# A change to a kernel

A Trainium2 kernel in raw Bass. Each change is traced through the code before it is run; then its result is given, and at the end why.

## The inputs

From the reference program:

~~~python
D_MODEL = 1024
BATCH = 1
SEQ = 512
DEPTH = 1
DEC_BATCH = 8
DEC_SEQ = 4
PAST_LEN = 2048
PAGE_SIZE = 128
D_MIX = D_MODEL
NSA_WIDTH = D_MIX // 2
GM_WIDTH = D_MIX - NSA_WIDTH
HEAD_DIM = 64
N_HEADS = NSA_WIDTH // HEAD_DIM
N_KV = 2
HPG = N_HEADS // N_KV
KV_WIDTH = N_KV * HEAD_DIM
L_BLK = 64
N_SEL = 16
WINDOW = 512
WIN_QBLK = 128
SEL_QBLK = 16
CMP_HIDDEN = 2 * HEAD_DIM
GM_DIM = 64
GM_GROUPS = GM_WIDTH // GM_DIM
CHUNK = 128
N_EGROUPS = 4
EXPERTS_PER_GROUP = 4
N_EXPERTS = N_EGROUPS * EXPERTS_PER_GROUP
TOP_K = 2
EXPERT_HIDDEN = 512
N_PROJ = NSA_WIDTH + 6 * KV_WIDTH + 3 * N_HEADS + 2 * GM_WIDTH
EPS = 1e-6
NEG_INF = -1e30
kernel_name = 'hymba_gmlp_nsa_hmoe_step'
~~~

The reference program's inputs, by name, type and shape:

~~~text
x_prompt: float32 [1, 512, 1024]
x_sample: float32 [8, 4, 1024]
cache_cmp_kv: float32 [1, 160, 128, 2, 2, 64]
cache_sel_kv: float32 [1, 160, 128, 2, 2, 64]
state_win_kv: float32 [1, 8, 512, 2, 2, 64]
page_table: int32 [8, 16]
norm1_g: float32 [1, 1024]
w_in: float32 [1, 1024, 2328]
pe_cmp: float32 [1, 2, 64, 64]
w_cmp1: float32 [1, 2, 4096, 128]
w_cmp2: float32 [1, 2, 128, 64]
gm_ln_g: float32 [1, 8, 64]
gm_ln_b: float32 [1, 8, 64]
w_spatial: float32 [1, 8, 128, 128]
b_spatial: float32 [1, 8, 128]
out_norm_g: float32 [1, 1024]
w_out: float32 [1, 1024, 1024]
norm2_g: float32 [1, 1024]
w_router_group: float32 [1, 1024, 4]
b_router_group: float32 [1, 4]
w_router_expert: float32 [1, 1024, 16]
b_router_expert: float32 [1, 16]
w_gate_e: float32 [1, 16, 1024, 512]
w_up_e: float32 [1, 16, 1024, 512]
w_down_e: float32 [1, 16, 512, 1024]
final_norm_g: float32 [1024]
~~~

## The kernel

This version passes the check below. Parts that the changes do not touch are left out, as marked.

~~~python
from contextlib import ExitStack
import numpy as np
import concourse.bass as bass
from concourse import mybir
F32 = mybir.dt.float32
I32 = mybir.dt.int32
U32 = mybir.dt.uint32
ALU = mybir.AluOpType
ACT = mybir.ActivationFunctionType
AX = mybir.AxisListType.X
P = 128
D = 1024
KD = D // P
SEQ = 512
NB, NT = 8, 4
NS = NB * NT
TOK = SEQ + NS
PT = SEQ // P
TILES = PT + 1
ROWS = [P] * PT + [NS]
H, HD, G, HPG = 8, 64, 2, 4
# ... lines 22 to 28 left out
W = 512
# ... lines 30 to 32 left out
WIN_SLOT = (4, 5, 4, 5, 5)
WIN_AT = (0, 0, 1024, 0, 0)
# ... lines 35 to 39 left out
E, EH = 16, 512
FE = EH // P
CAP = 128
# ... lines 43 to 59 left out
SLOT = 4096
# ... lines 61 to 63 left out
C_ID, C_ONE, C_TRI, C_IE = 0, 128, 256, 384
# ... lines 65 to 85 left out
def constants():
# ... lines 87 to 116 left out
    for hh in range(H):
        own = slice(64 * (hh // HPG), 64 * (hh // HPG) + 64)
# ... lines 119 to 136 left out
def hybrid_layer(nc, t, o):
    scratch_h2 = nc.dram_tensor("h2_rows", (TOK, D), F32, kind="Internal").ap()
    scratch_x3 = nc.dram_tensor("x3_rows", (TOK + CAP, D), F32, kind="Internal").ap()
    with ExitStack() as ctx:
# ... lines 141 to 143 left out
        def sem(name):
            if name not in sems:
                sems[name] = ctx.enter_context(nc.semaphore(name))
            return sems[name]
        ring = sb("ring", [P, 6, SLOT])
# ... lines 149 to 168 left out
        small = sb("small", [P, 160])
# ... lines 170 to 188 left out
        pb = [ps[:, i, :] for i in range(8)]
        ident = cst[:, C_ID:C_ID + P]
# ... lines 191 to 199 left out
        w1 = ring[:, 0:2, :].rearrange("p s (l h) -> p s l h", h=P)
        hc = work[:, 0:1024].rearrange("p (c n) -> p c n", c=2)
        xp = ring[:, 4, 0:1024].rearrange("p (i c l n) -> p c i l n", i=PT, c=2, l=32)
# ... lines 203 to 210 left out
        wss = tabs[0:NS, 2560:2816].rearrange("p (g n) -> p g n", g=GM)
        bst = tabs[:, 2816:2824]
        bss = tabs[0:NS, 2824:2832]
# ... lines 214 to 230 left out
        x2 = xr[:, :].rearrange("p (i n) -> p i n", i=TILES)
# ... lines 232 to 260 left out
        gate_slots = (ring[:, 2, :], ring[:, 4, :], xr[:, 0:SLOT])
        up_slots = (ring[:, 5, :], ring[:, 3, :], tabs[:, :])
        up_spare = (kvf[:, 0:SLOT // 2], cst[:, C_HS:C_HS + SLOT // 2])
        def up_weights(n):
            if n == 1:
                return [up_spare[k // 4][:, EH * (k % 4):EH * (k % 4) + EH] for k in range(KD)]
            whole = up_slots[n % 3] if n else ring[:, WU[0], :]
# ... lines 268 to 274 left out
        count_key = work[:, 1024:1024 + E - FIXED]
        rank = work[:, 1040:1040 + E - FIXED]
        caps = vcp[:, 0:E]
        excess = work[:, 1072:1072 + E]
        in_place = work[:, 1088:1088 + E - FIXED]
        counts = pb[6][:, E * TILES:E * TILES + E]
        def place_counts(r):
            return pb[7][:, 300:300 + E] if r == PT else pb[6][:, E * r:E * r + E]
# ... lines 283 to 294 stand in the diff
        down_slots = ([ring[:, 0, D * f:D * f + D] for f in range(FE)], [ring[:, 1, D * f:D * f + D] for f in range(FE)],
                      [work[:, D:2 * D], work[:, 2 * D:3 * D], xr[:, SLOT:SLOT + D], cst[:, C_HS:C_HS + D]])
        DOWN_LOADS = (16, 16, 16 * FE)
        token_row_i = kwT[:, :].bitcast(I32)
        last_slot = kwT[:, 0:1]
        def adds_to(n):
            return min(n, E - 2) if n < E else n - 2
        def y_to(n):
            if n in (E - 2, E - 1):
                at = LIGHT_CAP * (E - 1 - n)
                return y_last[at:at + LIGHT_CAP, :]
# ... lines 306 to 315 left out
        def expert_units(b, first, eng, last, ahead=None):
            def unit(e, half, par):
                return e, b * E + e, par, b * (E // 2) + half
# ... lines 319 to 344 left out
        def load_pages(eng, numbers, table, dst, name, part=slice(0, 256)):
            for j, page in enumerate(numbers):
                eng.dma_start(dst[:, 256 * j + part.start:256 * j + part.stop],
# ... lines 348 to 369 left out
        def _(sp):
            def load(dst, src, name):
                sp.dma_start(dst, src).then_inc(sem(name), 16)
            def w_in(nb):
                a, b = CUT[nb]
                dst = ring[:, WIN_SLOT[nb], WIN_AT[nb]:WIN_AT[nb] + KD * (b - a)].rearrange("p (k n) -> p k n", k=KD)
                load(dst, t["w_in"][:, a:b].rearrange("(k p) n -> p k n", p=P), "ring_in%d" % WIN_SLOT[nb])
            cmp_dst = ring[:, 2:4, :].rearrange("p s n -> p (s n)")
            load(vec[:, 0:KD], t["g1"], "g1_in")
            a, b = CUT[BLK_Q]
            wv = ring[:, WIN_SLOT[BLK_Q], 0:KD * (b - a)].rearrange("p (k n) -> p k n", k=KD)
# ... lines 381 to 457 left out
            def gate(e, n, par, turn):
                after(sp, "g_mm", n)
                load(ring[:, WG[par], :], slab("w_gate", e), "wg_in%d" % par)
# ... lines 461 to 463 left out
            def up(e, n, par, turn):
                after(sp, "u_mm", n)
                load(ring[:, WU[par], :], slab("w_up", e), "wu_in%d" % par)
            def up_in_turn(e, n):
                if n == 0:
                    load(ring[:, WU[0], :], slab("w_up", e), "wu_in1")
# ... lines 470 to 483 left out
            def down(e, n, par, turn):
                after(sp, "y_mm", 2 * n)
                load(ring[:, WD[par], :], slab("w_down", e), "wd_in%d" % par)
            gate_in_turn(0, 0)
            up_in_turn(0, 0)
            for n in range(FIXED):
                load(ring[:, n, :], slab("w_down", n), "wd_in%d" % n)
            sp.wait_ge(sem("osamp_mm"), 1)
            up_in_turn(1, 1)
            sp.wait_ge(sem("mix_used"), ORDER.index(PT) + 1)
            for n in range(2):
                load(gf[n], t["gf"][:, W * n:W * n + W].to_broadcast([P, W]), "vectors_in")
# ... lines 496 to 512 left out
            def down_in_turn(n):
                after(sp, "y_mm", 2 * n - 4)
                if n == E - 1:
                    for f in range(FE):
                        load(down_slots[n % 3][f], slab("w_down", placed[n])[:, D * f:D * f + D], "wd_last%d" % f)
                    return
                if n % 3 < 2:
                    load(ring[:, n % 3, :], slab("w_down", placed[n]), "wd_in%d" % (n % 3))
                    return
                for f in range(FE - 1 if n == FIXED else 0, FE):
                    if n == FIXED:
                        sp.wait_ge(sem("u_mm"), 2)
                    load(down_slots[2][f], slab("w_down", placed[n])[:, D * f:D * f + D], "wd_in2")
            for n in range(FIXED + 1, E):
                if n == E - 1:
                    down_in_turn(n - 1)
                if n == FIXED + 2:
# ... lines 530 to 532 left out
                    for f in range(FE - 1):
                        load(down_slots[2][f], slab("w_down", placed[FIXED])[:, D * f:D * f + D], "wd_in2")
                gate_in_turn(placed[n], n)
                if n > FIXED + 2:
                    up_in_turn(placed[n], n)
                if FIXED + 1 < n <= NEAR:
                    down_in_turn(n - 2)
                if NEAR <= n < E - 1:
                    down_in_turn(n - 1)
            down_in_turn(E - 1)
            sp.wait_ge(sem("flag_ready"), 1)
            more = sp.value_load(ints[0:1, 80:81], min_val=0, max_val=1)
            with sp.If(more != 0):
# ... lines 546 to 564 stand in the diff
                return nc.tensor.matmul(out, lhsT, rhs, start=start, stop=stop)
            def position_bias():
                te.wait_ge(sem("pacc_ready"), 1)
                te.wait_ge(sem("cst_in"), 16)
                te.wait_ge(sem("pe_in"), 80)
                for k in range(KD):
                    nc.tensor.transpose(pb[7][:, 128 + 32 * k:160 + 32 * k], g2w[:, P * k:P * k + P], ident[0:32, 0:32])
                for c in range(2):
                    ins = mm(pb[7][:, 500 + c:501 + c], pacc[:, c, :], ones[:, 0:1])
                ins.then_inc(sem("comp_mm"), 1)
            def compress(s, between=None):
# ... lines 576 to 586 left out
                raw = ring[:, 2:5, :].rearrange("p s n -> p (s n)")[:, 0:256 * count].rearrange(
# ... lines 588 to 608 left out
            def project(n):
# ... lines 610 to 616 left out
                wv = ring[:, WIN_SLOT[nb], WIN_AT[nb]:WIN_AT[nb] + KD * (b - a)].rearrange("p (k n) -> p k n", k=KD)
                if i == PT:
                    cols = (b - a) // 4
                    for k in range(KD):
                        for j in range(4):
                            ins = mm(bank[NS * j:NS * j + NS, 0:cols], xT[:, k, SEQ:TOK],
# ... lines 623 to 631 left out
            def turned(n):
                nb, i = divmod(n, TILES)
                rows = ROWS[i]
# ... lines 635 to 639 left out
                for m in range(turn[nb]):
# ... lines 641 to 646 left out
                    ins = nc.tensor.transpose(bank[:, 128 * m:128 * m + rows], src, ident[0:rows, 0:rows])
# ... lines 648 to 668 left out
            def importance(hf):
# ... lines 670 to 672 left out
                nc.tensor.transpose(pb[STREAM][0:32, 0:128], small[:, 96:128], ident).then_inc(sem("imp_mm"), 1)
            def window_turned(hf):
# ... lines 675 to 679 left out
                nc.tensor.transpose(pb[SMALL][0:32, 0:128], pwin[:, WIN:WINW], ident).then_inc(sem("win_turned"), 1)
# ... lines 681 to 691 left out
            def selected_turned(hf, m):
# ... lines 693 to 698 left out
                if m == 3:
                    nc.tensor.transpose(pb[SMALL][0:32, 0:128], psel[:, PAST:SELW], ident).then_inc(sem("sel_turned"), 1)
# ... lines 701 to 748 left out
            def compressed_turned(c):
                te.wait_ge(sem("pcp_ready"), c + 1)
                nc.tensor.transpose(pb[7][:, 128:256], xc, ident).then_inc(sem("pct_mm"), 1)
# ... lines 752 to 991 left out
            def second_rows_here(n):
                te.wait_ge(sem("in_slot"), TILES + 1)
                mm(pb[5 - n], second_here, h2[0][:, W * n:W * n + W], False, True).then_inc(sem("slot_mm"), 1)
# ... lines 995 to 1106 left out
            def down(e, n, par, turn, cap=CAP, in_turn=False):
# ... lines 1108 to 1116 left out
                for c in range(2):
                    for f in range(FE):
                        ins = mm(pb[4 + 2 * par + c][0:cap, :], he[par][:, f, 0:cap], wv[f][:, W * c:W * c + W], f == 0, f == FE - 1)
                    ins.then_inc(sem("y_mm"), 1)
# ... lines 1121 to 1146 left out
            def light_turned(n):
                te.wait_ge(sem("hl_ready"), split_before(n) + 1)
                after(te, "y_out0", n - 1)
                after(te, "y_out1", n - 1)
                for c in range(2):
                    ins = nc.tensor.transpose(pb[5 + 2 * (n % 2)][:, P * c:P * c + P], h_light[:, P * c:P * c + P], ident)
                ins.then_inc(sem("hl_turned"), 1)
            def light_down(n):
# ... lines 1155 to 1160 left out
                for f in range(FE):
# ... lines 1162 to 1164 left out
                    for d in range(2):
                        ins = mm(pb[4 + 2 * (n % 2)][64 * d:64 * d + 64, :], hT_light[:, P * c + 64 * q:P * c + 64 * q + LIGHT_CAP],
                                 wv[f][:, W * d:W * d + W], f == 0, f == FE - 1)
                        if f == FE - 1:
                            ins.then_inc(sem("y_mm"), 1)
# ... lines 1170 to 1200 left out
            def middle_down(n):
# ... lines 1202 to 1209 left out
                ins.then_inc(sem("y_mm"), 1)
# ... lines 1211 to 1214 left out
                ins.then_inc(sem("y_mm"), 1)
# ... lines 1216 to 1234 left out
            def tiny_turned(n):
# ... lines 1236 to 1238 left out
                nc.tensor.transpose(pb[5 + 2 * (n % 2)][:, 0:P], h_tiny, ident).then_inc(sem("hl_turned"), 1)
            def tiny_down(n):
# ... lines 1241 to 1243 left out
                for f in range(FE):
                    for d in range(4):
                        ins = mm(pb[4 + 2 * (n % 2)][32 * d:32 * d + TINY_CAP, 0:256], hT_tiny[:, 32 * f:32 * f + TINY_CAP],
                                 wv[f][:, 256 * d:256 * d + 256], f == 0, f == FE - 1)
                        if f == FE - 1 and d % 2:
                            ins.then_inc(sem("y_mm"), 1)
            def turn_of(n):
# ... lines 1251 to 1254 left out
                if n == 0:
                    for k in range(KD):
                        if k % 4 == 0:
                            te.wait_ge(sem("rt_exp"), 3 + k // 4)
                        ins = nc.tensor.transpose(pb[3][:, LIGHT_CAP * k:LIGHT_CAP * k + LIGHT_CAP],
                                                  xe[0][0:LIGHT_CAP, P * k:P * k + P], ident[0:LIGHT_CAP, 0:LIGHT_CAP])
# ... lines 1261 to 1274 left out
            def last_of(n):
                if is_tiny(n):
                    tiny_down(n)
                elif is_light(n):
                    light_down(n)
                elif is_split(n):
                    middle_down(n)
                else:
                    down(n, n, n % 2, n // 2, cap_of(n), True)
# ... lines 1284 to 1288 left out
            light_turned(0)
            first_of(1)
            turn_of(2)
            last_of(0)
            te.wait_ge(sem("flag_ready"), 1)
            for n in range(2, E - 1):
                first_of(n)
                turn_of(n + 1)
                last_of(n - 1)
                if is_tiny(n):
                    tiny_turned(n)
                elif is_light(n):
                    light_turned(n)
                elif is_split(n):
# ... lines 1303 to 1334 stand in the diff
                    for r in range(TILES):
                        tokens_in_slots(r, TILES * b)
                    weights_in_slots()
                te.wait_ge(sem("slots_ready"), 1 + 2 * PASSES)
                with te.Fori(1, PASSES) as b:
# ... lines 1340 to 1346 stand in the diff
            for k in range(KD):
                if k % (KD // 2) == 0:
                    act.wait_ge(sem("x_in%d" % (k > 0)), 16)
                A(sq[k], xT[:, k, :], ACT.Square).then_inc(sem("sq_ready"), 1)
            act.wait_ge(sem("recip"), 1)
            A(rtok, rtok, ACT.Sqrt).then_inc(sem("rstd"), 1)
            def compress(s):
                for c in range(2):
                    act.wait_ge(sem("cmp_mm"), 2 * s + c + 1)
                    bank = pb[6 + c]
                    if c == 0:
                        A(hc[:, c, P * s:P * s + P], bank[:, 0:128], ACT.Gelu_apprx_tanh,
                          bias=peb[:, c:c + 1]).then_inc(sem("hc_ready"), 1)
                        continue
                    for b in range(2):
                        at = P * s + 64 * b
                        ins = A(hc[:, c, at:at + 64].rearrange("p (g j n) -> p j g n", g=G, n=2),
                                bank[:, 64 * b:64 * b + 64].rearrange("p (j g n) -> p j g n", g=G, n=2),
                                ACT.Gelu_apprx_tanh, bias=peb[:, c:c + 1])
                    ins.then_inc(sem("hc_ready"), 1)
            def samples_projected(nb, n, bank):
# ... lines 1368 to 1372 left out
                for j in range(4):
                    r = slice(NS * j, NS * j + NS)
                    if nb >= BLK_V:
                        ins = A((vn, ug)[nb - BLK_V][0:NS, PT, P * j:P * j + P], bank[r, 0:P], ACT.Gelu_apprx_tanh,
                                scale=rtok[r, PT:TILES])
                    elif nb == BLK_Q:
                        g, h = j // 2, 2 * (j % 2)
                        ins = A(stg[0:NS, n % 2, :].rearrange("p (h g d) -> p g h d", h=HPG, g=G)[:, g, h:h + 2],
                                bank[r, 0:P].rearrange("p (h d) -> p h d", h=2), ACT.Copy, scale=rsq[r, PT:TILES])
                    elif nb == BLK_KC:
                        dst = stk[0:NS, 0, P * j:P * j + P] if j < 2 else kvn[0:NS, PT, P * (j - 2):P * (j - 1)]
                        ins = A(dst, bank[r, 0:P], ACT.Copy, scale=rtok[r, PT:TILES])
                    else:
                        keys = min(70 * j + 70, 256) - 70 * j
                        ins = A(kvn[0:NS, PT, 256 + 70 * j:256 + 70 * j + keys], bank[r, 0:keys], ACT.Copy,
                                scale=rtok[r, PT:TILES])
                        if j == 3:
                            ins = A(gates[0:NS, PT, :], bank[r, keys:70], ACT.Copy, scale=rtok[r, PT:TILES])
                ins.then_inc(sem("proj_out"), 1)
            def projected(n):
                nb, i = divmod(n, TILES)
                rows = ROWS[i]
# ... lines 1395 to 1398 left out
                elif nb >= BLK_V:
                    A((vn, ug)[nb - BLK_V][0:rows, i, :], bank[0:rows, :], ACT.Gelu_apprx_tanh, scale=rtok[0:rows, i:i + 1]).then_inc(sem("proj_out"), 1)
                elif nb == BLK_Q:
                    if i >= 2:
                        act.wait_ge(sem("turned"), i - 1)
                    for g in range(G):
                        ins = A(stg[0:rows, n % 2, :].rearrange("p (h g d) -> p g h d", h=HPG, g=G)[:, g],
                                bank[0:rows, :].rearrange("p (g h d) -> p g h d", h=HPG, g=G)[:, g],
                                ACT.Copy, scale=rsq[0:rows, i:i + 1])
                    ins.then_inc(sem("proj_out"), 1)
                elif nb == BLK_KC:
                    if i == 0:
                        act.wait_ge(sem("turned"), TILES)
                    A(stk[0:rows, i % 4, :], bank[0:rows, 0:256], ACT.Copy, scale=rtok[0:rows, i:i + 1])
                    A(kvn[0:rows, i, 0:256], bank[0:rows, 256:512], ACT.Copy, scale=rtok[0:rows, i:i + 1]).then_inc(sem("proj_out"), 1)
                else:
                    A(kvn[0:rows, i, 256:512], bank[0:rows, 0:256], ACT.Copy, scale=rtok[0:rows, i:i + 1])
                    A(gates[0:rows, i, :], bank[0:rows, 256:280], ACT.Copy, scale=rtok[0:rows, i:i + 1]).then_inc(sem("proj_out"), 1)
# ... lines 1417 to 1419 left out
            def compressed_weights(hf):
                act.wait_ge(sem("cmp_biased"), hf + 1)
                A(small[:, 96:128], small[:, 96:128], ACT.Exp, scale=-1.0, bias=small[:, 128:129],
                  accum_out=small[:, 131:132]).then_inc(sem("pc_exp"), 1)
            def window_weights(hf):
                act.wait_ge(sem("win_biased"), hf + 1)
                A(pwin, pwin, ACT.Exp, scale=-1.0, bias=small[:, 130:131],
                  accum_out=small[:, 133:134]).then_inc(sem("pw_ready"), 1)
# ... lines 1428 to 1431 left out
            def selected_weights(hf):
                act.wait_ge(sem("sel_low"), hf + 1)
                A(psel, psel, ACT.Exp, scale=-1.0, bias=small[:, 129:130],
                  accum_out=small[:, 132:133]).then_inc(sem("ps_ready"), 1)
# ... lines 1436 to 1454 left out
            def compressed_exp(c):
                act.wait_ge(sem("pcx_ready"), c + 1)
                A(xc, xc, ACT.Exp, scale=-1.0).then_inc(sem("pce_ready"), 1)
# ... lines 1458 to 1461 left out
            def exponentials(s):
# ... lines 1463 to 1468 left out
                for h in hs:
                    for g in range(G):
# ... lines 1471 to 1473 left out
                        A(v, v, ACT.Exp, scale=-1.0, bias=rt[:, 160 + u % 32:161 + u % 32],
                          accum_out=rt[:, total:total + 1]).then_inc(sem("probs"), 1)
# ... lines 1476 to 1502 left out
            A(gates[:, :, :], gates[:, :, :], ACT.Exp, scale=-1.0).then_inc(sem("gate_exp"), 1)
# ... lines 1504 to 1507 left out
            A(lst, lst, ACT.Sqrt).then_inc(sem("rstd"), 1)
            compress(3)
            for c in range(2):
                A(hp[:, c, :].rearrange("p (g i b) -> p i g b", g=G, i=PT),
                  pb[6 + c][:, 128:144].rearrange("p (i g b) -> p i g b", g=G, i=PT), ACT.Gelu_apprx_tanh,
                  bias=peb[:, c:c + 1]).then_inc(sem("hc_ready"), 1)
# ... lines 1514 to 1530 left out
            def gated_square(i):
                after(act, "mix_sq", i)
                A(vcp[0:ROWS[i], :], ug[0:ROWS[i], i, :], ACT.Square,
                  accum_out=rt[0:ROWS[i], 362 + i:363 + i]).then_inc(sem("mix_sq"), 1)
            def mix_square(i, junk):
                act.wait_ge(sem("mix_sq"), TILES + ORDER.index(i))
                A(junk, ov[0:ROWS[i], i, :], ACT.Square, accum_out=rt[0:ROWS[i], 367 + i:368 + i]).then_inc(sem("mix_sq"), 1)
            def mix_root(part, count):
                act.wait_ge(sem("recip"), count)
                A(part, part, ACT.Sqrt).then_inc(sem("rstd"), 1)
            def mixed(r):
# ... lines 1542 to 1545 left out
                for k in range(KD):
                    A(mixT[r % 2][:, k, 0:rows], pb[k // 4][:, P * (k % 4):P * (k % 4) + rows],
                      ACT.Copy, scale=vec[:, KD + k:KD + k + 1]).then_inc(sem("mixT_ready"), 1)
            def square_of(r, n):
# ... lines 1550 to 1552 left out
                A(work[0:ROWS[i], 2560:3072], x2[0:ROWS[i], i, W * n:W * n + W], ACT.Square,
                  accum_out=small[0:ROWS[i], 16 + 2 * i + n:17 + 2 * i + n]).then_inc(sem("x2_sq"), 1)
            def root_of(r):
                i = ORDER[r]
                act.wait_ge(sem("recip"), 5 + r)
                A(small[:, 48 + i:49 + i], small[:, 48 + i:49 + i], ACT.Sqrt).then_inc(sem("rstd"), 1)
            def normed(r):
                i = ORDER[r]
                rows = ROWS[i]
                act.wait_ge(sem("rstd"), 5 + r)
# ... lines 1563 to 1565 left out
            def rows_cleared():
                act.wait_ge(sem("mix_used"), TILES)
                for n in range(2):
                    A(xe[n].rearrange("p (c n) -> p c n", c=KD), ident[:, None, :].to_broadcast([P, KD, P]), ACT.Copy, scale=0.0).then_inc(sem("osamp_out"), 1)
# ... lines 1570 to 1599 left out
            nc.scalar.copy(ov[0:NS, PT, :], pb[3][0:NS, :]).then_inc(sem("osamp_out"), 1)
# ... lines 1601 to 1624 left out
            A(early_found, pb[1][0:CAP, 0:2], ACT.Copy, bias=EMPTY).then_inc(sem("osamp_out"), 1)
# ... lines 1626 to 1632 left out
            for n in range(2):
                nc.scalar.copy(xe[0][0:LIGHT_CAP, W * n:W * n + W], pb[0][LIGHT_CAP * n:LIGHT_CAP * n + LIGHT_CAP, :]
                               ).then_inc(sem("rt_exp"), 1)
            act.wait_ge(sem("slot_mm"), 3)
            nc.scalar.copy(xe[1][:, 0:W], pb[5]).then_inc(sem("rt_exp"), 1)
            def rows_out(n):
# ... lines 1639 to 1642 left out
                for c in range(4):
                    ins = A(xeT[par][:, c, 0:cap], pb[0][:, P * c:P * c + cap], ACT.Copy, scale=g2c[:, c:c + 1])
# ... lines 1645 to 1660 left out
            def y_out(n):
                act.wait_ge(sem("y_mm"), 2 * n + 1)
# ... lines 1663 to 1666 left out
                if cap == TINY_CAP:
                    for d in range(2):
                        ins = A(ye[par][0:TINY_CAP, 256 * d:256 * d + 256], pb[4 + 2 * par][32 * d:32 * d + TINY_CAP, 0:256],
                                ACT.Copy, scale=slot_w_low[32 * d:32 * d + TINY_CAP, n:n + 1])
                    ins.then_inc(sem("y_out0"), 1)
                    return
                if cap == MIDDLE_CAP:
                    A(ye[par][0:64, 0:512], pb[4 + 2 * par][0:64, :], ACT.Copy, scale=slot_w[0:64, n:n + 1])
                    act.wait_ge(sem("y_mm"), 2 * n + 2)
                    for d in range(2):
                        ins = A(ye[par][64:MIDDLE_CAP, 256 * d:256 * d + 256], pb[5 + 2 * par][32 * d:32 * d + MIDDLE_CAP - 64, 0:256],
                                ACT.Copy, scale=slot_w_rest[32 * d:32 * d + MIDDLE_CAP - 64, n:n + 1])
                    ins.then_inc(sem("y_out0"), 1)
                    return
                A(y_to(n)[:, 0:512], pb[4 + 2 * par][0:cap, :], ACT.Copy, scale=slot_w[0:cap, n:n + 1]).then_inc(sem("y_out0"), 1)
            def experts(b):
                if b:
                    rows_out(E * b)
                for n in range(E * b, E * b + E - 1):
                    silu(n)
                    rows_out(n + 1)
                    if n == 1:
                        act.wait_ge(sem("slots_ready"), 3)
                    if n > E * b:
                        y_out(n - 1)
                y_out(E * b + E - 2)
                silu(E * b + E - 1)
            experts(0)
            act.wait_ge(sem("flag_ready"), 1)
            more = act.value_load(ints[0:1, 80:81], min_val=0, max_val=1)
# ... lines 1697 to 1717 stand in the diff
                act.wait_ge(sem("slots_ready"), 1 + 2 * PASSES)
                for b in range(1, PASSES):
                    experts(b)
                    y_out(E * b + E - 1)
                squares_and_roots()
        @block.vector
        def _(dve):
            V = nc.vector
            chain = [0]
            def link(ins):
                chain[0] += 1
                ins.then_inc(sem("dve_step"), 1)
                dve.wait_ge(sem("dve_step"), chain[0])
# ... lines 1731 to 1742 left out
            link(V.tensor_scalar(rtok, pb[6][:, 0:TILES], 1.0 / D, EPS, ALU.mult, ALU.add))
            V.reciprocal(rtok, rtok).then_inc(sem("recip"), 1)
            dve.wait_ge(sem("rstd"), 1)
# ... lines 1746 to 1758 left out
            def turned(t):
                nb, i = divmod(t + BLK_Q * TILES, TILES)
                rows = ROWS[i]
                dve.wait_ge(sem("turned"), t + 1)
                bank = pb[4 + t % 2]
                if nb == BLK_Q:
                    ins = V.tensor_tensor(qT[:, :, i * P:i * P + rows],
                                          bank[:, :].rearrange("p (h n) -> p h n", h=HPG)[:, :, 0:rows],
                                          cst[:, C_QF:C_QF + HPG][:, :, None].to_broadcast([P, HPG, rows]), ALU.mult)
# ... lines 1768 to 1779 left out
                if t == TILES - 1:
                    dve.wait_ge(sem("turn_out"), TILES)
                    for g in range(G):
                        ins = V.tensor_tensor(
                            qbd[64 * g:64 * g + 64, :, 16 * g:16 * g + 16].rearrange("p b (h n) -> p b h n", h=HPG),
                            qT[64 * g:64 * g + 64, :, SEQ:TOK].rearrange("p h (b n) -> p b h n", b=NB),
                            cst[64 * g:64 * g + 64, C_QI:C_QI + HPG][:, None, :, None].to_broadcast([64, NB, HPG, NT]), ALU.mult)
# ... lines 1787 to 1800 left out
            V.tensor_tensor(wst, wst, cst[:, C_TRI:C_TRI + P][:, None, :].to_broadcast([P, GM, P]), ALU.mult
# ... lines 1802 to 1818 left out
            dve.wait_ge(sem("rstd"), 2)
# ... lines 1820 to 1891 left out
            def selected_scores(hf, m):
# ... lines 1893 to 1897 left out
                if m == 3:
                    dve.wait_ge(sem("sel_biased"), 4 * hf + 4)
                    V.tensor_reduce(ms, lows, AX, ALU.min).then_inc(sem("sel_low"), 1)
# ... lines 1901 to 1925 left out
            def bias(s):
# ... lines 1927 to 2027 left out
            for v in range(LAST + 6):
# ... lines 2029 to 2037 left out
                if v == LAST:
                    dve.wait_ge(sem("rstd"), 3)
# ... lines 2040 to 2047 left out
            dve.wait_ge(sem("rstd"), 4)
# ... lines 2049 to 2063 left out
            def routing_prepared():
                dve.wait_ge(sem("vectors_in"), 32)
# ... lines 2066 to 2095 left out
            def norm_of(r):
                i = ORDER[r]
                dve.wait_ge(sem("x2_sq"), 2 * r + 2)
                rs = small[:, 48 + i:49 + i]
                link(V.tensor_tensor(rs, small[:, 16 + 2 * i:17 + 2 * i], small[:, 17 + 2 * i:18 + 2 * i], ALU.add))
                link(V.tensor_scalar(rs, rs, 1.0 / D, EPS, ALU.mult, ALU.add))
                V.reciprocal(rs, rs).then_inc(sem("recip"), 1)
# ... lines 2103 to 2112 left out
            def chosen_of(r):
# ... lines 2114 to 2116 left out
                dve.wait_ge(sem("rstd"), 5 + r)
# ... lines 2118 to 2199 left out
            def tokens_from(found, dst):
                V.tensor_scalar(dst, found, EMPTY, None, ALU.add).then_inc(sem("slots_ready"), 1)
# ... lines 2202 to 2258 left out
            def rows_out(n):
# ... lines 2260 to 2263 left out
                V.tensor_tensor(xeT[par][:, 4:8, 0:cap], pb[1][:, :].rearrange("p (k n) -> p k n", k=4)[:, :, 0:cap],
                                g2c[:, 4:8][:, :, None].to_broadcast([P, 4, cap]), ALU.mult).then_inc(sem("xt_ready"), 1)
# ... lines 2266 to 2268 left out
            V.tensor_tensor(xeT[0][:, :, 0:LIGHT_CAP], pb[3][:, :].rearrange("p (k n) -> p k n", k=KD),
                            g2c[:, :, None].to_broadcast([P, KD, LIGHT_CAP]), ALU.mult).then_inc(sem("xt_ready"), 2)
            placed(4)
            dve.wait_ge(sem("slot_mm"), 4)
            V.tensor_copy(xe[1][:, W:2 * W], pb[4]).then_inc(sem("part_out"), 1)
# ... lines 2274 to 2283 left out
            def multiplied(n):
# ... lines 2285 to 2298 left out
                after(dve, "y_mm", 2 if n == 1 else 2 * n - 2)
                V.tensor_tensor(he[par][:, :, 0:cap], sg[par][:, :, 0:cap], pb[3][:, :].rearrange("p (f n) -> p f n", f=FE)[:, :, 0:cap], ALU.mult
                                ).then_inc(sem("h_ready"), 1)
            def split_columns(n):
                dve.wait_ge(sem("hl_turned"), split_before(n) + 1)
                dve.wait_ge(sem("y_mm"), 2 * n if same_kind(n) else 2 * n - 2)
# ... lines 2305 to 2311 left out
            def y_out(n):
                dve.wait_ge(sem("y_mm"), 2 * n + 2)
# ... lines 2314 to 2337 left out
            def last_expert_rows():
# ... lines 2339 to 2343 left out
                V.tensor_scalar(rows_of_last, token_row, last_slot, None, ALU.is_equal
                                ).then_inc(sem("last_rows"), 1)
                dve.wait_ge(sem("last_rows"), 2)
            def experts(b):
# ... lines 2348 to 2352 left out
                for n in range(E * b, E * b + E - 1):
# ... lines 2354 to 2358 left out
                    if n > E * b:
                        y_out(n - 1)
                    if is_split(n):
                        split_columns(n)
                    if n == 1:
                        last_expert_rows()
                y_out(E * b + E - 2)
                multiplied(E * b + E - 1)
                if b == 0:
                    split_columns(E - 1)
            experts(0)
            more = dve.value_load(ints[0:1, 80:81], min_val=0, max_val=1)
# ... lines 2371 to 2392 stand in the diff
                        ins = V.scalar_tensor_tensor(out=x2[:, i, W * n:W * n + W], in0=pb[SUM_BANK[i] + n], scalar=rs,
# ... lines 2394 to 2416 stand in the diff
                last_norm(3)
            steps = chain[0]
            with dve.If(more == 0):
                sums_and_norms()
            chain[0] = steps
            with dve.Else():
                V.tensor_tensor(over_shift, chosen, caps[:, None, None, :].to_broadcast([P, TILES, 2, E]), ALU.mult
                                ).then_inc(sem("over_step"), 1)
                dve.wait_ge(sem("over_step"), 1)
                V.tensor_reduce(over_by, over_shift, AX, ALU.add).then_inc(sem("over_step"), 1)
# ... lines 2427 to 2439 left out
                for b in range(1, PASSES):
                    experts(b)
                    y_out(E * b + E - 1)
                sums_and_norms()
        @block.gpsimd
        def _(po):
            def store(dst, src, name, n=16):
                po.dma_start(dst, src).then_inc(sem(name), 16)
            nc.gpsimd.iota(ints[:, 20:25], pattern=[[P, TILES]], base=0, channel_multiplier=1).then_inc(sem("iota"), 1)
            cmp_dst = ring[:, 2:4, :].rearrange("p s n -> p (s n)")
# ... lines 2450 to 2453 left out
            def selected(hf, part=slice(0, 256), held=None):
                for q in (1, 3):
                    load_pages(po, held[q] if hf else page_numbers(po, PAGES * q), t["sel_pages"], ring[:, SEL_SLOT[q], :],
# ... lines 2457 to 2460 left out
            for i in range(TILES):
                po.wait_ge(sem("proj_out"), BLK_KC * TILES + i + 1)
                dst = o[2][i * P:i * P + P] if i < PT else o[3]
                po.dma_start(dst, stk[0:ROWS[i], i % 4, :]).then_inc(sem("kvc_first" if i == 0 else "kvc_out"), 16)
            half_pages(2)
            for i in range(TILES):
                rows = ROWS[i]
                dst = o[4][i * P:i * P + P] if i < PT else o[5]
                po.dma_start(dst, kvn[0:rows, i, 0:256]).then_inc(sem("kv_out"), 16)
                po.wait_ge(sem("proj_out"), BLK_KW * TILES + i + 1)
                dst = o[6][i * P:i * P + P] if i < PT else o[7]
                po.dma_start(dst, kvn[0:rows, i, 256:512]).then_inc(sem("kv_out"), 16)
# ... lines 2473 to 2476 left out
            po.dma_start(o[8], vn[0:NS, PT, :]).then_inc(sem("kv_out"), 16)
# ... lines 2478 to 2485 left out
            nc.gpsimd.tensor_tensor(psel[:, 0:PAST].rearrange("p (b l) -> p b l", b=BLKS),
                                    penalty[:, :, None].to_broadcast([P, BLKS, L]),
                                    cst[:, C_OF:C_OF + L][:, None, :].to_broadcast([P, BLKS, L]), ALU.add
# ... lines 2489 to 2491 left out
            nc.gpsimd.iota(token_row_i, pattern=[[1, TOK]], base=0, channel_multiplier=0).then_inc(sem("iota"), 1)
            def raw_rows_stored(r):
                i = ORDER[r]
                rows = ROWS[i]
                po.wait_ge(sem("x2_ready"), 2 * r + 2)
                po.dma_start(scratch_x3[i * P:i * P + rows, :], x2[0:rows, i, :]).then_inc(sem("x2_out"), 16)
            def rows_stored(r):
                i = ORDER[r]
                rows = ROWS[i]
# ... lines 2501 to 2508 left out
            po.dma_start(scratch_x3[TOK:TOK + CAP, :], xe[1][0:CAP, :]).then_inc(sem("x2_out"), 16)
# ... lines 2510 to 2621 left out
~~~

## The check

Each version is built for the chip and then run in the instruction-level simulator with its race detector on. The run must end, and the outputs must be finite and agree with the reference within bounds. A version can fail by a data race, a semaphore race, a deadlock, NaN or inf, wrong values, a read of memory that it has not written, or a refusal by the build. The simulator fills memory that was never written with NaN and refuses most reads of bytes that still belong to an earlier tile. The race detector takes semaphore waits and drains, with what follows from them, as order. Queue order serves between TensorE's matmuls and transposes, except in the row-tile case below; on another engine it does not order a compute instruction's write after an earlier compute instruction's read, whatever the distance. It also counts as data races, when nothing orders them, two engines on one PSUM bank and 32-partition quadrant, reads included; two matmuls from different row tiles of one tiling mode into one bank and quadrant; and two Pool instructions in which different Q7 cores both read or both write the same 16 partitions, the cores being counted from each operand's start partition. A wait on an engine's compute instruction covers its earlier compute instructions. Most reads of SBUF or PSUM bytes last written under another tensor's name are refused, padding included.

## Change 1, to the kernel above

~~~diff
--- before.py
+++ after.py
@@ -283,12 +283,17 @@
         over_shift = work[:, 1104:1264].rearrange("p (i k e) -> p i k e", k=2, i=TILES)
         over_by = work[:, 1264:1274]
         expert_at = ints[:, 32:32 + E - FIXED]
-        SPREAD = ((0, 0), (0, 1), (1, 0), (1, 1), (4, 0), (4, 1), (2, 0), (2, 1), (3, 0), (3, 1))
+        SPREAD = ((0, 0), (0, 1), (1, 0), (1, 1), (4, 0), (2, 0), (2, 1), (3, 0), (4, 1), (3, 1))
         SUMMED = [[SPREAD.index((i, n)) + 1 for n in range(2)] for i in range(TILES)]
         SUM_BANK = (0, 2, 4, 6, 0)
         NORM_ORDER = (0, 1, 2, 4, 3)
         NORMED = [NORM_ORDER.index(i) for i in range(TILES)]
         gf = [buf[:, PT * W:TILES * W] for buf in (ugr, vnr)]
+        pt_quarters = x2[:, PT, 0:256]
+        gf_quarters = x2[:, PT, 256:512]
+        same_row = x2[:, PT, 512:512 + P]
+        four_units = x2[:, PT, 768:768 + NS]
+        SQUARED = (0, 1, PT, 2, 3)
         y_last = tabs[:, 1024:2048]
         token_row = work[:, 0:TOK]
         rows_of_last = cst[:, C_SL:C_SL + TOK]
@@ -546,19 +551,19 @@
                 with sp.Fori(1, PASSES) as b:
                     expert_units(b, gate_up, sp, down)
             sp.wait_ge(sem("y_all"), 1)
-            for i in range(TILES):
-                if i == PT:
-                    sp.wait_ge(sem("y_mm"), 2 * E - 2)
-                load(x2[0:ROWS[i], i, :], scratch_x3[i * P:i * P + ROWS[i], :], "x3_in%d" % min(i, 3))
-            for i in NORM_ORDER[0:TILES - 1]:
+            for i in (2, 0, 1, 3):
+                load(x2[:, i, :], scratch_x3[i * P:i * P + P, :], "x3_in%d" % i)
+            sp.wait_ge(sem("y_mm"), 2 * E - 2)
+            load(pt_quarters, scratch_x3[SEQ:TOK, :].rearrange("p (q n) -> q p n", q=4), "vectors_in")
+            load(gf_quarters, t["gf"].rearrange("o (q n) -> q o n", q=4).to_broadcast([4, NS, 256]), "vectors_in")
+            for i in NORM_ORDER[0:TILES - 2]:
                 sp.wait_ge(sem("out_ready"), NORMED[i] + 1)
-                dst = o[0][i * P:(i + 1) * P, :] if i < PT else o[1]
-                sp.dma_start(dst, x2[0:ROWS[i], i, :]).then_inc(sem("stored"), 16)
+                sp.dma_start(o[0][i * P:(i + 1) * P, :], x2[:, i, :]).then_inc(sem("stored"), 16)
             i = NORM_ORDER[TILES - 1]
             for n in range(2):
                 sp.wait_ge(sem("out_ready"), TILES + n)
                 sp.dma_start(o[0][i * P:(i + 1) * P, W * n:W * n + W], x2[:, i, W * n:W * n + W]).then_inc(sem("stored"), 16)
-            sp.wait_ge(sem("stored"), 16 * (TILES + 1))
+            sp.wait_ge(sem("stored"), 16 * (TILES + 4))
         @block.tensor
         def _(te):
             def mm(out, lhsT, rhs, start=True, stop=True):
@@ -1303,32 +1308,45 @@
                     middle_turned(n)
             last_of(E - 2)
             first_of(E - 1)
-            light_turned(E - 1)
             more = te.value_load(ints[0:1, 80:81], min_val=0, max_val=1)
-            last_of(E - 1)
-            def last_expert_spread(i, n):
+            def own_rows(i, n):
+                te.wait_ge(sem("x3_in%d" % i), 16)
+                te.wait_ge(sem("y_out%d" % n), E - 1)
+                mm(pb[SUM_BANK[i] + n], ident, x2[:, i, W * n:W * n + W], True, False)
+            def last_expert_spread(i, n, has_own):
                 j = SUMMED[i][n] - 1
                 te.wait_ge(sem("last_rows"), 2)
-                te.wait_ge(sem("y_out%d" % n), E)
+                if i == PT and n == 1:
+                    te.wait_ge(sem("x3_summed"), 5)
+                    te.wait_ge(sem("x3_sq"), SQUARED.index(PT) + 1)
+                    mm(pb[SUM_BANK[0] + 1][:, 0:1], same_row, small[:, 2 * PT:2 * PT + 1]).then_inc(sem("spread_mm"), 1)
+                    return
+                for half in range(2):
+                    if i == PT or n == half:
+                        te.wait_ge(sem("y_out%d" % half), E)
                 bank = pb[SUM_BANK[i] + n]
                 if i == PT:
-                    te.wait_ge(sem("x3_summed"), SUMMED[0][n])
-                    for q in (2 * n, 2 * n + 1):
-                        ins = mm(bank[NS * (q % 2):NS * (q % 2) + NS, 0:256], rows_of_last[:, SEQ:TOK],
+                    te.wait_ge(sem("x3_summed"), SUMMED[0][0])
+                    for q in range(4):
+                        ins = mm(bank[NS * q:NS * q + NS, 0:256], rows_of_last[:, SEQ:TOK],
                                  y_last[:, 256 * q:256 * q + 256])
-                elif i in (2, 3):
-                    te.wait_ge(sem("x3_in%d" % i), 16 if i < 3 else 32)
-                    mm(bank, ident, x2[:, i, W * n:W * n + W], True, False)
-                    ins = mm(bank, rows_of_last[:, P * i:P * i + P], y_last[:, W * n:W * n + W], False, True)
                 else:
-                    ins = mm(bank, rows_of_last[:, P * i:P * i + P], y_last[:, W * n:W * n + W])
+                    onto = i == 3 or i == 2 and n == 1
+                    if onto and not has_own:
+                        own_rows(i, n)
+                    ins = mm(bank, rows_of_last[:, P * i:P * i + P], y_last[:, W * n:W * n + W], not onto, True)
                 ins.then_inc(sem("spread_mm"), 1)
-            def last_experts_spread():
+            def last_experts_spread(own):
                 for i, n in SPREAD:
-                    last_expert_spread(i, n)
+                    last_expert_spread(i, n, own and i == 2)
             with te.If(more == 0):
-                last_experts_spread()
+                light_turned(E - 1)
+                last_of(E - 1)
+                own_rows(2, 1)
+                last_experts_spread(True)
             with te.Else():
+                light_turned(E - 1)
+                last_of(E - 1)
                 te.wait_ge(sem("y_out0"), E)
                 te.wait_ge(sem("y_out1"), E)
                 for b in range(1, PASSES):
@@ -1340,7 +1358,7 @@
                     expert_units(b, gate_up, te, down, rows_turned)
                 te.wait_ge(sem("y_out0"), PASSES * E)
                 te.wait_ge(sem("y_out1"), PASSES * E)
-                last_experts_spread()
+                last_experts_spread(False)
         @block.scalar
         def _(act):
             A = nc.scalar.activation
@@ -1697,21 +1715,41 @@
             y_out(E - 1)
             def squares_and_roots():
                 A(small[:, 159:160], cst[:, C_ONE:C_ONE + 1], ACT.Sqrt)
-                def square_and_root(i):
+                def square(i):
                     if i in (2, 3):
                         act.wait_ge(sem("spread_mm"), SUMMED[i][1])
+                        if i == 2:
+                            act.wait_ge(sem("x3_summed"), 6)
                         A(ring[:, 2 + i // 4, D * (i % 4):D * (i % 4) + D].rearrange("p (n w) -> p n w", n=2),
                           ps[:, SUM_BANK[i]:SUM_BANK[i] + 2, :], ACT.Square,
                           accum_out=small[:, 2 * i:2 * i + 1]).then_inc(sem("x3_sq"), 1)
+                    elif i == PT:
+                        act.wait_ge(sem("x3_summed"), 5)
+                        A(ring[:, 3, 0:256], pt_quarters, ACT.Square, accum_out=small[:, 2 * i:2 * i + 1]
+                          ).then_inc(sem("x3_sq"), 1)
                     else:
-                        act.wait_ge(sem("x3_summed"), SUMMED[i][1] if i < 2 else 6)
-                        A(ring[0:ROWS[i], 2 + i // 4, D * (i % 4):D * (i % 4) + D], x2[0:ROWS[i], i, :], ACT.Square,
-                          accum_out=small[0:ROWS[i], 2 * i:2 * i + 1]).then_inc(sem("x3_sq"), 1)
-                    act.wait_ge(sem("x3_sq"), NORMED[i] + 1)
-                    A(small[:, 32 + i:33 + i], small[:, 2 * i:2 * i + 1], ACT.Sqrt, bias=small[:, 16:17], scale=1.0 / D
-                      ).then_inc(sem("rstd"), 1)
-                for i in NORM_ORDER:
-                    square_and_root(i)
+                        act.wait_ge(sem("x3_summed"), SUMMED[i][1])
+                        A(ring[:, 2, D * i:D * i + D], x2[:, i, :], ACT.Square,
+                          accum_out=small[:, 2 * i:2 * i + 1]).then_inc(sem("x3_sq"), 1)
+                def root(i):
+                    act.wait_ge(sem("x3_sq"), SQUARED.index(i) + 1)
+                    if i == PT:
+                        act.wait_ge(sem("spread_mm"), SUMMED[PT][1])
+                    A(small[:, 32 + i:33 + i], pb[SUM_BANK[0] + 1][:, 0:1] if i == PT else small[:, 2 * i:2 * i + 1], ACT.Sqrt,
+                      bias=small[:, 16:17], scale=1.0 / D).then_inc(sem("rstd"), 1)
+                square(0)
+                root(0)
+                square(1)
+                root(1)
+                square(PT)
+                square(2)
+                root(2)
+                root(PT)
+                square(3)
+                root(3)
+                act.wait_ge(sem("out_ready"), NORMED[PT] + 1)
+                for q in range(4):
+                    act.dma_start(o[1][:, 256 * q:256 * q + 256], pt_quarters[NS * q:NS * q + NS, :]).then_inc(sem("stored"), 16)
             with act.If(more == 0):
                 squares_and_roots()
             with act.Else():
@@ -2371,22 +2409,21 @@
             y_out(E - 1)
             def summed(i, n):
                 j = SUMMED[i][n]
-                if n == 0:
-                    dve.wait_ge(sem("x3_in%d" % min(i, 3)), 16 if i < 3 else 32)
+                if i == PT:
+                    dve.wait_ge(sem("vectors_in"), 16 * (5 + 2))
+                elif n == 0:
+                    dve.wait_ge(sem("x3_in%d" % i), 16)
                 dve.wait_ge(sem("spread_mm"), j)
                 bank = pb[SUM_BANK[i] + n]
                 if i == PT:
-                    for q in (2 * n, 2 * n + 1):
-                        v = x2[0:NS, PT, 256 * q:256 * q + 256]
-                        ins = V.tensor_tensor(v, bank[NS * (q % 2):NS * (q % 2) + NS, 0:256], v, ALU.add)
+                    ins = V.tensor_tensor(pt_quarters, bank[:, 0:256], pt_quarters, ALU.add)
                 else:
                     v = x2[:, i, W * n:W * n + W]
-                    ins = V.tensor_tensor(v, bank, v, ALU.add)
+                    ins = V.tensor_tensor(bank if i == 2 else v, bank, v, ALU.add)
                 ins.then_inc(sem("x3_summed"), 1)
             def last_norm(i):
-                rows = ROWS[i]
                 dve.wait_ge(sem("rstd"), 5 + TILES + NORMED[i])
-                rs = small[0:rows, 32 + i:33 + i]
+                rs = small[:, 32 + i:33 + i]
                 link(V.reciprocal(small[:, 32 + i:33 + i], small[:, 32 + i:33 + i]))
                 if i in (2, 3):
                     for n in range(2):
@@ -2394,23 +2431,28 @@
                                                      in1=gf[n], op0=ALU.mult, op1=ALU.mult)
                         if i == 3 or n == 1:
                             ins.then_inc(sem("out_ready"), 1)
+                elif i == PT:
+                    V.scalar_tensor_tensor(out=pt_quarters, in0=pt_quarters, scalar=rs, in1=gf_quarters,
+                                           op0=ALU.mult, op1=ALU.mult).then_inc(sem("out_ready"), 1)
                 else:
                     for n in range(2):
-                        v = x2[0:rows, i, W * n:W * n + W]
-                        ins = V.scalar_tensor_tensor(out=v, in0=v, scalar=rs, in1=gf[n][0:rows, :],
+                        v = x2[:, i, W * n:W * n + W]
+                        ins = V.scalar_tensor_tensor(out=v, in0=v, scalar=rs, in1=gf[n],
                                                      op0=ALU.mult, op1=ALU.mult)
                     ins.then_inc(sem("out_ready"), 1)
             def sums_and_norms():
                 dve.wait_ge(sem("vectors_in"), 64)
                 link(V.memset(small[:, 0:16], 1.0))
                 link(V.memset(small[:, 16:17], EPS))
+                link(V.tensor_reduce(four_units, ident.rearrange("p (q m) -> p m q", q=4), AX, ALU.add))
+                link(V.tensor_copy(same_row.rearrange("p (q m) -> p q m", q=4), four_units[:, None, :].to_broadcast([P, 4, NS])))
                 summed(0, 0)
                 summed(0, 1)
                 summed(1, 0)
                 summed(1, 1)
                 summed(4, 0)
                 last_norm(0)
-                summed(4, 1)
+                summed(2, 0)
                 last_norm(1)
                 last_norm(2)
                 last_norm(4)
~~~

### Trace

1. The diff in order:
   - Setup: SPREAD is reordered. Views pt_quarters, gf_quarters, same_row and four_units are laid over x2[:, PT]. SQUARED is added.
   - SP: x3 loads in order 2, 0, 1, 3; two quarter loads on vectors_in; the PT store leaves; the final stored count rises.
   - TE: light_turned and last_of(E-1) move into both branches; own_rows is new; the PT spread fills bank 0 only; a one-column matmul goes to bank 1.
   - ACT: square and root are split, and four PT stores are issued here.
   - DVE: summed(2,0) writes bank 4, PT works on 128 partitions, and two helper constants are built.

2. Indices. SUMMED becomes 0:[1,2], 1:[3,4], 2:[6,7], 3:[8,10], PT:[5,9]. SUM_BANK gives banks 0/1, 2/3, 4/5, 6/7 and 0/1. NORMED is 0, 1, 2, 4, 3 for tiles 0 to 4. DVE's sums run (0,0), (0,1), (1,0), (1,1), (4,0), (2,0), so x3_summed reaches 1 to 6 and never more. The waits for 1, 2, 4, 5 and 6 agree.

3. x2[:, PT] is xr[:, 4096:5120], which down_slots[2] lends as weights. Expert 14 has 14 % 3 = 2, so TE reads it until y_mm 30. SP waits `2 * E - 2` = 30 before both quarter loads. DVE builds its constants after y_out(E - 1), which waits y_mm 32. Columns 0:256, 256:512, 512:640 and 768:800 are disjoint. That reuse closes.

4. Shapes. The PT source is scratch rows 512..543 viewed as [4, 32, 256], and the destination is [128, 256]. Element order matches: partition 32q+p receives quarter q of row p. The partition axis is only on dim 0 of the SBUF side. The gf source repeats each quarter over 32 rows; a source may repeat. Whether dma_start demands equal ranks is not settled by the printed lines, and the Trainium skill does not say; the element counts are equal.

5. vectors_in. DVE waits 32 in routing, 64 at the start of sums_and_norms, and now `16 * (5 + 2)` = 112. The two new loads give 32, so five earlier loads are needed. Only the two gf loads are visible; the others are in left-out lines. With four earlier loads 112 would never come. With five, 112 is the whole total, so that wait itself is unambiguous.
   The remaining question is the wait for 64: could the new increments help meet it while gf is still landing? SP issues them after y_all and y_mm 30, and the printed lines show no wait for 64 on vectors_in before those. If 64 was already observed earlier on a chain leading to y_all or y_mm, the wait is settled. If not, it may be a semaphore race. The deciding lines are left out. A fifth load coexisting with the passing wait for 64 does imply that something orders it, so the constant and the old wait are consistent only in that reading.

6. own_rows(2,1) writes bank 5 with start and without stop. Expert 14 has parity 0 and used banks 4/5; `y_out1` >= E - 1 = 15 covers its evacuation. Expert 15 uses banks 6/7. No later start falls in bank 5 before (2,1) adds with start False. As the PSUM page of the Trainium skill states, a write without first_mm adds where the bit is set, and the identity matmul set it. In Else has_own is False, so own_rows is issued just before. Tile 3 does this in banks 6 and 7, after PT has waited y_out0 and y_out1 >= 16.

7. PT spread: (4,0) writes bank 0 in four 32-partition quarters, all with K = 128, hence one row tile. x3_summed >= 1 says DVE has read bank 0. DVE adds [128, 256] into pt_quarters after spread_mm 5. y_last needs both halves; both y_out waits are there.

8. (2,0) fills bank 4 with start and stop. DVE writes `bank if i == 2`, an fp32 PSUM write with one PSUM input and one SBUF input, which is legal. TE is in bank 5 meanwhile. ACT square(2) waits spread_mm 7 and x3_summed 6 before reading banks 4/5. last_norm(2) follows rstd, so ACT is out.

9. (4,1): TE waits x3_summed 5 and x3_sq 3. ACT squares in order 0, 1, PT, 2, 3, matching SQUARED. same_row[p, j] is 1 where p % 32 = j % 32: four_units sums four diagonal blocks, then is copied four times, each linked. The matmul sums four quarter sums into pb[1][:, 0:1]; all 128 partitions get the row total. Bank 1 was read by summed(0,1) before x3_summed 2. root(PT) waits spread_mm 9.

10. Deadlock by hand: ACT square(PT) needs only x3_summed 5; DVE reaches (4,0) without any norm. square(2) needs sum 6, which follows last_norm(0), whose root is already issued. root(PT) needs TE's ninth step, which needs x3_sq 3, already past. square(3) needs spread_mm 10. No cycle.

11. Roots are issued 0, 1, 2, PT, 3, as NORMED says. out_ready runs 1, 2, 3, 4 for PT, then 5 and 6. SP stores tiles 0, 1, 2 at 1, 2, 3 and tile 3's halves at 5 and 6; ACT stores PT at 4. Stores: 3 + 2 + 4 = 9 = TILES + 4, so 144 is reached. x3_in3 now has one load, and the waits fell from 32 to 16.

12. Weighing: arithmetic, banks and counts close. The riskiest new access is the pair of quarter loads sharing vectors_in. The wait for 112 closes it if five loads precede; the wait for 64 then rests on an unseen order. The leading forecast is a pass, with a semaphore race as the next possibility and a hang after it.

Verdict before the run: it passes the check (chance of passing: 62 in 100).

### Result

The version deadlocked.

~~~text
DeadlockException: Deadlock detected!
simulate(): machine quiescent with 7 timeline(s) still parked — deadlock:
  The program has branches, so an instruction said to be still to come may never run.
  Core 0: DVE is stuck at I-10078 (EventSemaphore, just before kernel.py:2419): vectors_in (Sem120) is 96 and must be >= 112. Everything found on this core that adds to it has run; SP I-2544 (DMACopy, kernel.py:377) is the last in program order.
  Core 0: PE is stuck at I-6197 (EventSemaphore, just before kernel.py:570): x3_summed (Sem231) is 4 and must be >= 5. DVE I-10079 (TensorTensor, kernel.py:2419) would add 1, but comes 1 instruction after I-10078, where DVE is stuck; 7 more instructions would add to it.
  Core 0: ACT is stuck at I-7826 (Activation, kernel.py:1728): x3_summed (Sem231) is 4 and must be >= 5. DVE I-10079 (TensorTensor, kernel.py:2419) would add 1, but comes 1 instruction after I-10078, where DVE is stuck; 7 more instructions would add to it.
  Core 0: SP is stuck at I-2546 (DMACopy, kernel.py:561): out_ready (Sem153) is 0 and must be >= 1. DVE I-10084 (TensorScalarPtr, kernel.py:2440) would add 1, but comes 4 instructions after I-10078, where DVE is stuck; 11 more instructions would add to it.
  Core 0: PL is stuck at I-13382 (EventSemaphore): barrier_Pool_Activation_PE_DVE_SP_gather (Sem96) is 0 and must be >= 4. SP I-13379 (Drain, just after kernel.py:565) would add 1, but comes 6 instructions after I-2546, where SP is stuck; 3 more instructions would add to it.
~~~

## Trying a fix

Step 5's four-load case happened: DVE sticks with vectors_in at 96, wanting 112. The change's `16 * (5 + 2)` must be 96. Its wait for 64 then counts all earlier loads, so SP must observe 64 before issuing the quarter loads, lest their increments stand in.

~~~diff
--- before.py
+++ after.py
@@ -555,4 +555,5 @@
                 load(x2[:, i, :], scratch_x3[i * P:i * P + P, :], "x3_in%d" % i)
             sp.wait_ge(sem("y_mm"), 2 * E - 2)
+            sp.wait_ge(sem("vectors_in"), 64)
             load(pt_quarters, scratch_x3[SEQ:TOK, :].rearrange("p (q n) -> q p n", q=4), "vectors_in")
             load(gf_quarters, t["gf"].rearrange("o (q n) -> q o n", q=4).to_broadcast([4, NS, 256]), "vectors_in")
@@ -2411,5 +2412,5 @@
                 j = SUMMED[i][n]
                 if i == PT:
-                    dve.wait_ge(sem("vectors_in"), 16 * (5 + 2))
+                    dve.wait_ge(sem("vectors_in"), 16 * (4 + 2))
                 elif n == 0:
                     dve.wait_ge(sem("x3_in%d" % i), 16)
~~~

The total is 64 + 32 = 96, so DVE passes and PE, ACT and SP follow. SP's wait for 64 puts both new increments after the four earlier ones, which makes DVE's wait for 64 safe; those four need nothing from this point, so no cycle arises. What remains is a fault behind the deadlock, in the quarter layout, the one-column matmul or the bank reuse; each closes on paper. Chance of passing: 83 in 100.

The patched version passed the check.

The run confirms the count of 96 and shows no second fault behind the deadlock; the patched version was not run on a chip. The constant cures the fault. SP's wait for 64 was not tested alone. "SP must observe 64" is a guess at left-out lines, which may already order the earlier loads, so the wait may add more order than needed. The patch keeps all of the change and gives up a little of SP's freedom to issue early.

## Why change 1 failed

The rule is arithmetic in the code: a semaphore wait above the sum of all its increments never returns. Before the change, DVE's highest printed wait on this semaphore was 64, exactly the four loads that existed, so it could be met. A chip would hang too; the Trainium skill's page on debugging hangs names an unsatisfiable semaphore wait as a usual cause. No chip run is shown.

The trace in hindsight. Step 5 stood at the right line and computed the need correctly: "so five earlier loads are needed" and "With four earlier loads 112 would never come." It then leaned towards a fifth load without showing one, and ended by calling the constant and the old wait "consistent only in that reading".

The printed evidence pointed the other way. The old `dve.wait_ge(sem("vectors_in"), 64)` at the head of `sums_and_norms` comes from passing code and equals exactly four loads. Before the change, it was the last printed wait on that semaphore, ahead of the norms that read `gf`. Had a fifth load existed, some order that is not printed would have had to keep it from helping to meet 64, as the step itself says. Five is therefore the reading that needed extra support.

The step was right to ask whether the new increments could help to meet 64. An increment is safe there when it is ordered after the wait, or after the increments that the wait counted. The patched version prints such an order in SP's own wait for 64; its pass does not tell whether left-out lines gave one already.

Step 10 declared "No cycle" after saying that square(PT) "needs only x3_summed 5", without carrying over that this sum depends on the unproved 112. Step 12 then said that "arithmetic, banks and counts close", though the count of vectors_in did not, and ranked a semaphore race above the hang.

To carry over. When a change adds loads to a semaphore already in use, derive a wait that must cover them all from the old full count plus 16 per added load. Here 64 + 32 is 96, and a larger constant can be reached only if a further increment exists.
